# A change to a kernel

A Trainium2 kernel in raw Bass. Each change is traced through the code before it is run; then its result is given, and at the end why.

## The inputs

From the reference program:

~~~python
D_MODEL = 1024
BATCH = 1
SEQ = 256
DEPTH = 1
DEC_BATCH = 8
DEC_SEQ = 1
PAST_LEN = 2048
PAGE_SIZE = 128
D_CONV = D_MODEL
CONV_W = 3
N_RET_HEADS = 4
RET_DK = D_MODEL // N_RET_HEADS
RET_DV = 2 * RET_DK
RET_QK = N_RET_HEADS * RET_DK
RET_VDIM = N_RET_HEADS * RET_DV
RET_CHUNK = 128
ROPE_BASE = 10000.0
N_EXPERTS = 32
TOP_K = 4
D_FF = D_MODEL
SWIGLU_ALPHA = 1.702
SWIGLU_LIMIT = 7.0
EXPERT_BLOCK = 128
NORM_EPS = 1e-5
SPLIT_WIDTHS = (D_CONV, D_CONV, D_CONV, RET_QK, RET_QK, RET_VDIM, RET_VDIM, D_MODEL, D_MODEL)
N_IN_COLS = sum(SPLIT_WIDTHS)
kernel_name = "hybrid_conv_retention_moe_step"
_drawn_inputs = setup_inputs
def setup_inputs(seed: int = 0) -> dict:
    key = jax.random.key(seed)
    ks = jax.random.split(key, 20)
    f32 = jnp.float32
    nrm = lambda k, s, sc: jax.random.normal(k, s, f32) * sc
    return {
        "x_prompt": nrm(ks[0], (BATCH, SEQ, D_MODEL), 1.0),
        "x_sample": nrm(ks[1], (DEC_BATCH, DEC_SEQ, D_MODEL), 1.0),
        "state_conv": nrm(ks[2], (DEPTH, DEC_BATCH, CONV_W - 1, D_CONV), 0.5),
        "state_ret": nrm(ks[3], (DEPTH, DEC_BATCH, N_RET_HEADS, RET_DK, RET_DV), 0.1),
        "norm1": 1.0 + nrm(ks[4], (DEPTH, D_MODEL), 0.02),
        "w_in": nrm(ks[5], (DEPTH, D_MODEL, N_IN_COLS), D_MODEL ** -0.5),
        "conv_w": nrm(ks[6], (DEPTH, CONV_W, D_CONV), CONV_W ** -0.5),
        "w_a": nrm(ks[7], (DEPTH, D_CONV, D_MODEL), D_CONV ** -0.5),
        "w_b": nrm(ks[8], (DEPTH, RET_VDIM, D_MODEL), RET_VDIM ** -0.5),
        "w_o": nrm(ks[9], (DEPTH, D_MODEL, D_MODEL), D_MODEL ** -0.5),
        "norm2": 1.0 + nrm(ks[10], (DEPTH, D_MODEL), 0.02),
        "w_router": nrm(ks[11], (DEPTH, D_MODEL, N_EXPERTS), D_MODEL ** -0.5),
        "b_router": nrm(ks[12], (DEPTH, N_EXPERTS), 0.01),
        "w_e1": nrm(ks[13], (DEPTH, N_EXPERTS, D_MODEL, 2 * D_FF), D_MODEL ** -0.5),
        "b_e1": nrm(ks[14], (DEPTH, N_EXPERTS, 2 * D_FF), 0.02),
        "w_e2": nrm(ks[15], (DEPTH, N_EXPERTS, D_FF, D_MODEL), D_FF ** -0.5),
        "b_e2": nrm(ks[16], (DEPTH, N_EXPERTS, D_MODEL), 0.02),
        "norm_f": 1.0 + nrm(ks[17], (D_MODEL,), 0.02),
    }
def setup_inputs(seed=0):
    import zlib
    import numpy as np
    out = dict(_drawn_inputs(seed))
    spreads = {}
    factors = {'b_router': 2.813, 'b_e1': 5.501, 'b_e2': 6.277, 'norm_f': 2.87}
    for name, (base, spread) in spreads.items():
        noise = np.random.default_rng([zlib.crc32(name.encode()), seed]).standard_normal(out[name].shape)
        drawn = base * np.exp(spread * noise) if base else spread * noise
        out[name] = __import__('jax').numpy.asarray(drawn.astype(out[name].dtype))
    for name, factor in factors.items():
        out[name] = (out[name] * factor).astype(out[name].dtype)
    return out
~~~

## The kernel

This version passes the check below. Parts that the changes do not touch are left out, as marked.

~~~python
import concourse.bass as bass
from concourse import mybir
from contextlib import ExitStack
import numpy as np
F32 = mybir.dt.float32
BF16 = mybir.dt.bfloat16
I32 = mybir.dt.int32
ALU = mybir.AluOpType
ACT = mybir.ActivationFunctionType
AX = mybir.AxisListType
D = 1024
LP = 256
NS = 8
T = LP + NS
TT = 3
ROWS = (128, 128, NS)
KD = D // 128
# ... lines 18 to 22 left out
E = 32
TOP = 4
SLOTS = 64
PAIRS = E // 2
MAX_ROUNDS = -(-T // SLOTS)
ALPHA = 1.702
LIMIT = 7.0
EPS = 1e-5
PRIMED = 1
ADDS = 5
ADD_BANKS = (3, 6, 7, 4, 2)
TURN_BANKS = (5, 3)
Y_BANKS = (4, 2)
ADD_TILES = ((0, 0), (0, 1), (1, 0), (1, 1))
TILE_ORDER = (2, 0, 1)
SPLITS = ((0, 2, 0, D), (0, 0, 0, D), (1, 2, 0, D), (1, 0, 0, D),
          (0, 1, 0, D // 2), (0, 1, D // 2, D), (1, 1, 0, D // 2), (1, 1, D // 2, D))
RANKED = 4096.0
RING = 12
CH = 2048
MIXER_CHUNKS = 5 * RING
W1_CHUNKS = 4
W2_CHUNKS = W1_CHUNKS // 2
W1_KS, W2_FS = KD // W1_CHUNKS, KD // W2_CHUNKS
PAIR_CHUNKS = 2 * (W1_CHUNKS + W2_CHUNKS)
WIDE = W1_KS * 2 * D
SLOT_CHUNKS = WIDE // CH
RING_SLOTS = RING // SLOT_CHUNKS
WIDE_SLOTS = RING_SLOTS + 2
FIRST_ORDER = (0, 1, 2, 3, 6, 4, 5, 7, 8, 9, 10, 11)
# ... lines 53 to 58 stand in the diff
C_SLOT = C_KDEC + 2 * H
C_THR = C_SLOT + SLOTS
C_PICK = C_THR + MAX_ROUNDS
C_COS = C_PICK + E + 2
C_SIN, C_COSK, C_SINK = C_COS + T, C_COS + 2 * T, C_COS + 3 * T
C_MASK = C_COS + 4 * T
N_CONST = C_MASK + H * LP
# ... lines 66 to 70 left out
def shape_constants():
    f = np.float32
    c = np.zeros((128, N_CONST), f)
    pos = np.concatenate([np.arange(LP), np.full(NS, PAST)]).astype(f)
# ... lines 75 to 91 left out
    for part in range(3):
# ... lines 93 to 123 left out
def slot_of(pair, n):
    return ring_position(pair, n) % WIDE_SLOTS
def round_of_fillings():
    count, nth = [0] * WIDE_SLOTS, {}
    for pair in range(PAIRS):
        for n in range(PAIR_CHUNKS):
            if ring_position(pair, n) is not None and (n % 2 == 0 or not is_wide(pair)):
                at = slot_of(pair, n)
                count[at] += 1
                nth[pair, n] = count[at]
    return nth, count
FILLING, ROUND_FILLINGS = round_of_fillings()
LOOP_FILLINGS = 2 * PAIR_CHUNKS // WIDE_SLOTS
assert all(FILLING[pair + 2, n] == FILLING[pair, n] + LOOP_FILLINGS
           for pair in range(SPARE_PAIRS, PAIRS - 3) for n in range(0, PAIR_CHUNKS, 2))
def laid_out_mixer(inputs):
    parts = [inputs[name][0, row:row + 512, c:c + 512].reshape(4, 128, 512).transpose(1, 0, 2)
             for name, row, c, _ in mixer_parts()]
    for n in range(2):
        parts[n] = parts[n].reshape(128, 4, 4, 128).transpose(0, 2, 1, 3).reshape(128, 4, 512)
    return np.ascontiguousarray(np.stack(parts)).reshape(MIXER_CHUNKS, 128, CH)
def laid_out_experts(inputs):
    w1 = np.asarray(inputs["w_e1"][0]).reshape(PAIRS, W1_CHUNKS, 2 * W1_KS, 128, 2 * D).transpose(0, 1, 3, 2, 4)
    w2 = np.asarray(inputs["w_e2"][0]).reshape(PAIRS, W2_CHUNKS, 2 * W2_FS, 128, D).transpose(0, 1, 3, 2, 4)
# ... lines 148 to 153 stand in the diff
def laid_out_rows(inputs):
    return along_partitions(np.concatenate((inputs["state_conv"][0].reshape(2 * NS, D), inputs["conv_w"][0],
                                            inputs["norm1"], inputs["norm2"])))
def laid_out_tail(inputs):
    p = np.arange(128)
    same_row = (p[:, None] % 32 == p[None, :] % 32).astype(np.float32)
    return np.concatenate([same_row, np.repeat(inputs["norm_f"].reshape(4, 256), 32, axis=0)], axis=1)
# ... lines 161 to 167 left out
def mixer_order():
# ... lines 169 to 189 left out
    now, last, n = 0.0, 0.0, 0
    values_at = {}
    for event, work in main:
# ... lines 193 to 211 left out
        if n < H * NS and n // NS in values_at and now - values_at[n // NS] > VALUES_TO_STEP \
# ... lines 213 to 216 left out
            last = now
# ... lines 218 to 223 left out
    at = {e: i for i, e in enumerate(order)}
# ... lines 225 to 229 left out
def bank_plan(order):
# ... lines 231 to 243 left out
        elif what in ("rsT", "kt"):
            use(event, TURN_BANK)
        elif what in ("sc", "ss"):
            use(event, SUM_BANK)
        elif what in ("out", "st"):
# ... lines 249 to 263 left out
    for i, h in enumerate(DEFERRED):
# ... lines 265 to 267 left out
def build(nc, a, o):
# ... lines 269 to 271 left out
    with ctx:
        def sb(name, shape, dt=F32):
            return ctx.enter_context(nc.sbuf_tensor(name, shape, dt))
        def sem(name):
            return ctx.enter_context(nc.semaphore(name))
        ring = sb("ring", [128, RING, CH])
        hx = sb("hx", [128, TT, D])
        cst = sb("cst", [128, N_CONST])
# ... lines 280 to 285 stand in the diff
        rgc = sb("rgc", [128, 2, TT, 2])
        rounds_i = sb("rounds_i", [128, 1], I32)
        hs = sb("hs", [128, D // 4])
        arena = sb("arena", [128, 21700])
        def view(at, *dims):
            n = int(np.prod(dims))
            assert at + n <= 21700
            v = arena[:, at:at + n]
            if len(dims) == 2:
                v = v.rearrange("p (a b) -> p a b", a=dims[0])
            if len(dims) == 3:
                v = v.rearrange("p (a b c) -> p a b c", a=dims[0], b=dims[1])
            return v
# ... lines 299 to 321 left out
        S = [view(17480 + 1024 * n, 2, DV) for n in range(3)]
# ... lines 323 to 337 left out
        spare = [hx[:, 2, :], view(15072, D), cst[:, C_COS + D:C_COS + 2 * D]]
# ... lines 339 to 344 left out
        Pg = view(14400, TT * 2, SLOTS)
        pick = view(2240, SLOTS).bitcast(BF16).rearrange("p (e s) -> p e s", e=2)
        xgT = view(0, KD, 128)
        gcl = view(1024, 512)
# ... lines 349 to 355 stand in the diff
        pgT = view(21344, LP + 32)
        n2b = cst[:, C_COS + D:C_COS + 2 * D]
        b2 = view(17148, D)
        b1 = view(18172, 2 * D)
        bp = view(20320, D).bitcast(BF16)
        P32 = view(10560, 2, SLOTS)
        bp2 = view(19808, D // 2).bitcast(BF16)
        bias_rest = view(10816, 2 * D)
        bias_part = view(12864, D).bitcast(BF16)
        wide_slots = [ring[:, 2 * SLOT_CHUNKS * n:2 * SLOT_CHUNKS * (n + 1), :].rearrange("p a n -> p (a n)")
                      for n in range(RING_SLOTS // 2)] + [view(2368, 2 * WIDE)]
        slots = [wide_slots[n // 2][:, WIDE * (n % 2):WIDE * (n % 2 + 1)] for n in range(WIDE_SLOTS)]
        same_row, nfs, nfb = slots[0][:, 0:128], slots[0][:, 128:384], slots[0][:, 384:384 + D]
        tri_b = sb("tri_b", [128, 128], BF16)
        ones_b = sb("ones_b", [128, 128], BF16)
        sel_b = sb("sel_b", [128, TT, E], BF16)
        rs_t = sb("rs_t", [128, 128])
        sample_part = view(10816 + 3 * D // 2, 3 * D // 2).bitcast(BF16).rearrange("p (n d) -> p n d", n=3)
        psum = [ctx.enter_context(nc.psum_tensor(f"bank{n}", [128, 512], F32)) for n in range(8)]
# ... lines 375 to 379 left out
        def mask(h, n):
            return cst[:, C_MASK + h * LP:C_MASK + h * LP + n]
        v_kept_dram = nc.dram_tensor("v_kept", (len(DEFERRED), 128, 2, DV), F32, kind="Internal").ap()
        k_kept_dram = nc.dram_tensor("k_kept", (len(DEFERRED), 128, 2, DK), F32, kind="Internal").ap()
        v_dram = nc.dram_tensor("v_decode", (H, NS, DV), F32, kind="Internal").ap()
        chunk = [sem(f"chunk{n}") for n in range(RING)]
# ... lines 386 to 392 stand in the diff
        cst_in = [sem(f"cst_in{n}") for n in range(3)]
        par_in, router_in, router_ready, row0_out = sem("par_in"), sem("router_in"), sem("router_ready"), sem("row0_out")
        const_set = sem("const_set")
        raw_in = [sem(f"raw_in{n}") for n in range(2)]
        first_w = [[sem(f"first_w{j}_{n}") for n in range(2)] for j in range(3)]
# ... lines 398 to 422 left out
        cols_ready, pick_ready, pick_read, P_ready = sem("cols_ready"), sem("pick_ready"), sem("pick_read"), sem("P_ready")
        gathered, xg_lo, xg_hi = sem("gathered"), sem("xg_lo"), sem("xg_hi")
        pg_turned, pgT_ready = sem("pg_turned"), sem("pgT_ready")
        up_done, g_clip, u_clip, sig_ready, ug_ready, act_ready = (sem("up_done"), sem("g_clip"), sem("u_clip"),
                                                                   sem("sig_ready"), sem("ug_ready"), sem("act_ready"))
        act_turned, actT_ready, down_done = sem("act_turned"), sem("actT_ready"), sem("down_done")
        y_ready, y_hi_ready = sem("y_ready"), sem("y_hi_ready")
        combined, added, round_done = sem("combined"), sem("added"), sem("round_done")
# ... lines 431 to 437 stand in the diff
            bank, n = plan[name]
            if n > 1:
                pe.wait_ge(emptied[bank], n - 1)
            return psum[bank]
        def fills(ins, name):
            ins.then_inc(filled[plan[name][0]], 1)
        def read(eng, name):
            bank, n = plan[name]
            eng.wait_ge(filled[bank], n)
            return psum[bank]
        def empties(ins, name):
            ins.then_inc(emptied[plan[name][0]], 1)
        def was_read(eng, name):
            bank, n = plan[name]
            eng.wait_ge(emptied[bank], n)
# ... lines 453 to 458 stand in the diff
        @block.sync
        def _(sp):
            def load_tables(n):
                c = slice(TABLE_PARTS[n], TABLE_PARTS[n + 1])
                sp.dma_start(cst[:, c], a["tables"][:, c]).then_inc(cst_in[n], 16)
            mixer = [last for *_, last in mixer_parts()]
            assert len(mixer) == MIXER_CHUNKS
# ... lines 466 to 469 left out
            def load_first(j, n):
                c = slice(512 * j, 512 * (j + 1))
                sp.dma_start(ring[:, n, c], w_mixer[n][:, c]).then_inc(first_w[j][n] if j < 3 else chunk[n], 16)
# ... lines 473 to 483 left out
            for n in range(2, MIXER_CHUNKS):
                if n >= RING:
                    slot_free(n - RING)
                sp.dma_start(ring[:, n % RING, :], w_mixer[n]).then_inc(chunk[n % RING], 16)
                if n in (2, 3):
                    load_tables(2 * (n - 2))
            def used(it, n):
                if n < 2 * W1_CHUNKS:
                    e, part = divmod(n, W1_CHUNKS)
                    if part == W1_CHUNKS - 1:
                        sp.wait_ge(up_done, 2 * it + (e + 1))
                    else:
                        sp.wait_ge(chunk_used, COUNTED * it + ((W1_CHUNKS - 1) * e + part + 1))
                else:
                    e, part = divmod(n - 2 * W1_CHUNKS, W2_CHUNKS)
                    if part == W2_CHUNKS - 1:
                        sp.wait_ge(down_done, 2 * it + (e + 1))
                    else:
                        sp.wait_ge(chunk_used, COUNTED * it + (2 * (W1_CHUNKS - 1) + (W2_CHUNKS - 1) * e + part + 1))
            def load_spare(pair, parts):
                src = w_pairs[pair, PAIR_CHUNKS // 2 - 1][:, WIDE:2 * WIDE]
                for part in parts:
                    if part < len(spare):
                        dst, c = spare[part], slice(D * part, D * (part + 1))
                    else:
                        at = D * len(spare) + 512 * (part - len(spare))
                        dst, c = (spare_low, spare_high)[part - len(spare)], slice(at, at + 512)
                    sp.dma_start(dst, src[:, c]).then_inc(spare_in, 16)
            def load_pair(it, pair, number, fresh=False):
                def is_free(n):
# ... lines 514 to 516 left out
                    elif number == 0:
                        if not fresh:
                            return
                        if n < RING_SLOTS:
                            for part in range(SLOT_CHUNKS):
                                slot_free(MIXER_CHUNKS - RING + SLOT_CHUNKS * n + part)
# ... lines 523 to 528 left out
                    else:
                        before = position - WIDE_SLOTS - ring_position(number - 1, 0)
                        used(it - 1, before)
                for n in FIRST_ORDER if number == 0 else range(PAIR_CHUNKS):
                    src = w_pairs[bass.ds(pair, 1), n // 2].rearrange("o p n -> p (o n)")
                    mine = src[:, WIDE * (n % 2):WIDE * (n % 2 + 1)]
                    if ring_position(number, n) is None:
                        if number > 0:
                            used(it - 1, n)
                            load_spare(number, range(SPARE_PARTS))
                        elif not fresh:
                            load_spare(number, range(SPARE_PARTS))
# ... lines 541 to 549 stand in the diff
                    elif not is_wide(number):
                        if number == 0 and fresh and n == WIDE_SLOTS:
                            was_filled(sp, ("st", DEFERRED[0], 1))
                            sp.wait_ge(xn2_ready, 4)
                            load_spare(0, range(1, SPARE_PARTS))
# ... lines 555 to 558 left out
                        sp.dma_start(dst, mine).then_inc(slot_in[at], 16)
                        if number == 0 and fresh and n == 4:
# ... lines 561 to 564 left out
                    elif n % 2 == 0:
                        is_free(n + 1)
                        sp.dma_start(wide_slots[at // 2], src).then_inc(slot_in[at], 16)
            def load_rest(r):
                for pair in range(1, 4):
# ... lines 570 to 578 left out
            rounds = sp.value_load(rounds_i[0:1, 0:1], min_val=1, max_val=MAX_ROUNDS)
            with sp.If(rounds > 1):
                with sp.Fori(1, rounds) as r:
                    sp.wait_ge(down_done, 2 * PAIRS * r)
                    load_pair(r * PAIRS, 0, 0)
                    load_rest(r)
            sp.wait_ge(up_done, 2 * PAIRS * rounds)
            sp.dma_start(slots[0][:, 0:384], a["tail"]).then_inc(tail_in, 16)
# ... lines 587 to 590 left out
            for j in range(4):
                sp.dma_start(o["y_sample"][:, 0, 256 * j:256 * (j + 1)], hs[32 * j:32 * j + NS, :]).then_inc(y_out, 16)
            sp.wait_ge(y_scaled, 1)
            sp.dma_start(o["y_prompt"][0, 0:128, :], hx[:, 0, :]).then_inc(y_out, 16)
            sp.wait_ge(y_scaled, 2)
            sp.dma_start(o["y_prompt"][0, 128:256, 0:512], hx[:, 1, 0:512]).then_inc(y_out, 16)
# ... lines 597 to 599 left out
        def _(pool):
            pool.memset(stat[:, :], 1.0).then_inc(const_set, 1)
# ... lines 602 to 608 left out
            pool.memset(hs[:, :], 0.0).then_inc(hs_zero, 1)
# ... lines 610 to 643 left out
            pool.dma_start(hx[0:NS, 2, :], a["x_sample"][:, 0, :]).then_inc(x_in[2], 16)
            was_filled(pool, ("rs", H - 1))
            for t in range(2):
                pool.dma_start(hx[:, t, :], a["x_prompt"][0, 128 * t:128 * (t + 1), :]).then_inc(x_in[t], 16)
            pool.wait_ge(rT_ready, H)
            was_filled(pool, ("ss", H - 1))
            pool.memset(pgT[:, T:LP + 32], 0.0).then_inc(pad_zero, 1)
# ... lines 651 to 662 left out
            def rest(i):
                part, t, lo, hi = SPLITS[i]
# ... lines 665 to 675 left out
            pool.wait_ge(gathered, 2 + PRIMED)
# ... lines 677 to 679 left out
            rounds = pool.value_load(rounds_i[0:1, 0:1], min_val=1, max_val=MAX_ROUNDS)
            pool.wait_ge(routed, 1)
            with pool.Fori(0, rounds) as r:
                with pool.Fori(0, PAIRS) as pair:
                    it = r * PAIRS + pair
                    e = 2 * pair + 2
                    pool.wait_ge(P_ready, 2 * it + (2 + PRIMED))
                    pool.tensor_copy(rgc[:, :, :, :], rg[:, :, :, bass.ds(e, 2)]).then_inc(cols_ready, 1)
                    pool.wait_ge(pick_read, it + (1 + PRIMED))
# ... lines 689 to 691 left out
                pool.wait_ge(cols_ready, PAIRS * (r + 1))
# ... lines 693 to 696 left out
            pool.wait_ge(added, ADDS * PAIRS * rounds + ADDS)
            pool.wait_ge(tail_in, 32)
            pool.tensor_tensor(y_gained, hx[:, 1, 512:D], nfb[:, 512:D], ALU.mult).then_inc(gained, 1)
        @block.scalar
        def _(ac):
            for primed in (xg_lo,):
                ac.sem_inc(primed, PRIMED)
# ... lines 704 to 711 left out
            for event in order:
                what, *which = event
                if what == "prep":
                    n = which[0]
                    ac.wait_ge(S_in[n % 3], 16 * (n // 3 + 1))
                    ac.activation(S[n % 3], S[n % 3], ACT.Copy, scale=gamma(n // NS)).then_inc(S_scaled, 1)
                    continue
                if what == "dot":
# ... lines 720 to 728 left out
                    ac.activation(rq[:, n % SUMMED, :], S[n % 3][:, 0, :], ACT.Copy, scale=qv[:, h % 2, b:b + 1]).then_inc(rq_half, 1)
# ... lines 730 to 749 left out
                elif what == "kt":
# ... lines 751 to 753 left out
                    for t in range(2):
                        ins = ac.activation(ktok[:, t, :], bank[:, DK * t:DK * (t + 1)], ACT.Copy,
                                            scale=cst[:, C_KDEC + 2 * h + t:C_KDEC + 2 * h + t + 1])
# ... lines 757 to 780 left out
                elif what == "sqr":
# ... lines 782 to 786 left out
                    ac.activation(sq[:, :, :], rT[:, NV * h:NV * (h + 1), :], ACT.Square).then_inc(sq_ready, 1)
# ... lines 788 to 823 left out
            def norm2(t):
                n = ROWS[t]
                ac.activation(squares2[t][0:n, :], hx[0:n, t, :], ACT.Square, accum_out=stat[0:n, t:t + 1]).then_inc(sumsq2, 1)
                ac.wait_ge(mean2, TILE_ORDER.index(t) + 1)
                ac.activation(stat[:, 6 + t:7 + t], stat[:, 3 + t:4 + t], ACT.Sqrt).then_inc(root2, 1)
            def split(part, t, lo=0, hi=D):
# ... lines 830 to 835 left out
                ac.activation(dst, xn2[t][0:n, lo:hi], ACT.Copy).then_inc(part_ready, 1)
# ... lines 837 to 844 left out
            for j in range(4):
                ac.activation(hs[32 * j:32 * j + NS, :], hx[0:NS, 2, 256 * j:256 * (j + 1)], ACT.Copy).then_inc(hs_ready, 1)
# ... lines 847 to 858 left out
            for part in range(3):
                ac.activation(xps[32 * part:32 * part + NS, :], sample_part[0:NS, part, :], ACT.Copy).then_inc(xps_ready, 1)
# ... lines 861 to 866 left out
            def low_half(g):
                ac.wait_ge(gathered, 2 * g + (1 + PRIMED))
                ac.activation(xgT[:, 0:4, :], psum[6][:, :].rearrange("p (k s) -> p k s", k=4), ACT.Copy).then_inc(xg_lo, 1)
            def state_half(i, g):
                ac.activation(st_kept[i][:, g, :], read(ac, ("st", DEFERRED[i], g))[:, :], ACT.Copy).then_inc(kept_read, 1)
# ... lines 872 to 878 left out
            split(1, 1, D // 2, D)
            ac.wait_ge(rest_ready, len(SPLITS))
            state_half(1, 0)
            state_half(1, 1)
# ... lines 883 to 890 stand in the diff
                    ac.activation(pgT[:, 0:T], psum[TURN_BANKS[0]][:, 0:T], ACT.Copy).then_inc(pgT_ready, 1)
                    for e in range(2):
                        ac.wait_ge(g_clip, 2 * it + e + 1)
# ... lines 894 to 921 stand in the diff
            ac.wait_ge(gained, 1)
            ac.activation(y_gained, y_gained, ACT.Copy, scale=stat[:, 11:12]).then_inc(y_last, 1)
            ac.wait_ge(y_last, 1)
            ac.dma_start(o["y_prompt"][0, 128:256, 512:D], y_gained).then_inc(y_out, 16)
# ... lines 926 to 928 left out
        def _(v):
            steps = [0]
            for primed in (P_ready, xg_hi):
                v.sem_inc(primed, PRIMED)
            v.sem_inc(added, ADDS)
            def own(ins):
                steps[0] += 1
                ins.then_inc(dve, 1)
            def settle():
                v.wait_ge(dve, steps[0])
# ... lines 939 to 957 left out
            def mean_to(src, dst, out_sem):
                v.tensor_scalar(dst, src, 1.0 / D, EPS, ALU.mult, ALU.add).then_inc(out_sem, 1)
# ... lines 960 to 971 left out
            v.tensor_tensor(x_squares[:, 0, :], x_squares[:, 0, :], x_squares[:, 1, :], ALU.add).then_inc(x_summed, 1)
# ... lines 973 to 979 left out
            def normalize():
# ... lines 981 to 984 left out
                v.tensor_copy(xsT[:, :, 0:NS], xnT[:, :, LP:T]).then_inc(xsT_ready, 1)
            def rotate(event):
# ... lines 987 to 1000 left out
                v.tensor_tensor(dst[:, j, :], rot[:, 2, :], rot[:, 3, :], ALU.add).then_inc(qk_ready, 1)
# ... lines 1002 to 1004 left out
            for event in order:
                what, *which = event
                if what == "prep":
# ... lines 1008 to 1013 left out
                    v.scalar_tensor_tensor(S[n % 3][:, 1, :], vb[n % 2], ks[:, h % 2, NS + b:NS + b + 1],
                                           S[n % 3][:, 1, :], ALU.mult, ALU.add).then_inc(S_new, 1)
                elif what == "dot":
# ... lines 1017 to 1019 left out
                    v.scalar_tensor_tensor(rq[:, n % SUMMED, :], S[n % 3][:, 1, :], qv[:, h % 2, NS + b:NS + b + 1],
                                           rq[:, n % SUMMED, :], ALU.mult, ALU.add).then_inc(rq_ready, 1)
# ... lines 1022 to 1031 left out
                elif what == "sqr":
                    h = which[0]
                    v.wait_ge(sq_ready, h + 1)
                    v.tensor_tensor(sq[:, 0:2, :], sq[:, 0:2, :], sq[:, 2:4, :], ALU.add).then_inc(sq_half, 1)
                    v.wait_ge(sq_half, h + 1)
                    v.tensor_tensor(sq[:, 0, :], sq[:, 0, :], sq[:, 1, :], ALU.add).then_inc(sq_sum, 1)
# ... lines 1038 to 1147 left out
            def choose(tiles, some):
# ... lines 1149 to 1159 left out
                v.tensor_tensor(sel_b[:, some, :], gt[:, some, :], ceq[:, some, :], ALU.add).then_inc(selected, 1)
# ... lines 1161 to 1164 left out
            for t in TILE_ORDER:
# ... lines 1166 to 1176 left out
                else:
                    was_read(v, ("wo", 2, 0))
                    v.tensor_tensor(hx[0:n, t, :], hx[0:n, t, :], ws[0:n, :], ALU.add).then_inc(h_decode, 1)
# ... lines 1180 to 1239 left out
            def high_half(g):
                v.wait_ge(gathered, 2 * g + (2 + PRIMED))
                v.tensor_copy(xgT[:, 4:8, :], psum[7][:, :].rearrange("p (k s) -> p k s", k=4)).then_inc(xg_hi, 1)
# ... lines 1243 to 1255 left out
            v.wait_ge(P_ready, 1 + PRIMED)
# ... lines 1257 to 1264 left out
            rounds = v.value_load(rounds_i[0:1, 0:1], min_val=1, max_val=MAX_ROUNDS)
            slots = slot_no.rearrange("p (o s) -> p o s", o=1).to_broadcast([128, 2 * TT, SLOTS])
            def per_slot(n):
                return rgc[:, n, :, :].rearrange("p t (e o) -> p (t e) o", o=1).to_broadcast([128, 2 * TT, SLOTS])
            def one_hots(g, it):
                v.wait_ge(cols_ready, g)
                v.wait_ge(gathered, 2 * g + PRIMED)
                v.tensor_tensor(P, slots, per_slot(0), ALU.is_equal).then_inc(P_ready, 1)
                v.wait_ge(P_ready, 2 * g + (1 + PRIMED))
                v.wait_ge(pg_turned, it + PRIMED)
                v.tensor_tensor(Pg, P, per_slot(1), ALU.mult).then_inc(P_ready, 1)
            def add_results(n):
                v.wait_ge(combined, ADDS * n + 1)
                v.tensor_tensor(hs[:, :], hs[:, :], psum[ADD_BANKS[0]][:, 0:256], ALU.add).then_inc(added, 1)
                for i, (t, c) in enumerate(ADD_TILES):
                    v.wait_ge(combined, ADDS * n + (i + 2))
                    v.tensor_tensor(hx[:, t, 512 * c:512 * (c + 1)], hx[:, t, 512 * c:512 * (c + 1)],
                                    psum[ADD_BANKS[i + 1]][:, :], ALU.add).then_inc(added, 1)
                v.wait_ge(added, ADDS * n + 2 * ADDS)
            def activate(it, e):
                v.wait_ge(up_done, 2 * it + (e + 1))
                v.tensor_scalar(gcl, psum[2 * e][:, :], LIMIT, None, ALU.min).then_inc(g_clip, 1)
                if e == 1:
                    v.wait_ge(act_turned, 2 * it + 1)
                v.tensor_scalar(ucl, psum[2 * e + 1][:, :], LIMIT, -LIMIT, ALU.min, ALU.max).then_inc(u_clip, 1)
                v.wait_ge(g_clip, 2 * it + e + 1)
                v.wait_ge(u_clip, 2 * it + e + 1)
                v.scalar_tensor_tensor(ucl, ucl, 1.0, gcl, ALU.add, ALU.mult).then_inc(ug_ready, 1)
# ... lines 1293 to 1299 stand in the diff
                activate(it, 0)
                one_hots(it + 1, it + 1)
                activate(it, 1)
# ... lines 1303 to 1317 stand in the diff
            v.wait_ge(hs_inv, 1)
            v.scalar_tensor_tensor(hs[:, :], hs[:, :], stat[:, 14:15], nfs, ALU.mult, ALU.mult).then_inc(hs_out, 1)
            for t, n in ((0, D), (1, D // 2)):
                v.wait_ge(root3, t + 1)
                v.reciprocal(stat[:, 10 + t:11 + t], stat[:, 8 + t:9 + t]).then_inc(inv3, 1)
                v.wait_ge(inv3, t + 1)
                v.scalar_tensor_tensor(hx[:, t, 0:n], hx[:, t, 0:n], stat[:, 10 + t:11 + t], nfb[:, 0:n],
                                       ALU.mult, ALU.mult).then_inc(y_scaled, 1)
        @block.tensor
        def _(pe):
            at = [0]
            for primed in (pg_turned, gathered, pick_read):
                pe.sem_inc(primed, PRIMED)
            def chunk_ready(n):
                pe.wait_ge(chunk[n % RING], 16 * (n // RING + 1))
            def weight(n, k):
                return ring[:, n % RING, 512 * k:512 * (k + 1)]
            first = {}
# ... lines 1336 to 1340 left out
            def project(event):
                _, name, j = event
# ... lines 1343 to 1351 left out
            def project_first(event):
                _, name, j = event
# ... lines 1354 to 1557 left out
            for half in range(2):
# ... lines 1559 to 1568 left out
                if half == 0:
                    pe.wait_ge(P_ready, 1 + PRIMED)
# ... lines 1571 to 1576 left out
            rounds = pe.value_load(rounds_at, min_val=1, max_val=MAX_ROUNDS)
            pe.wait_ge(kept_read, 2)
            pe.wait_ge(emptied[1], uses[1])
            def gather(g):
                pe.wait_ge(P_ready, 2 * g + (1 + PRIMED))
                pe.wait_ge(xg_lo, g + PRIMED)
                pe.wait_ge(xg_hi, g + PRIMED)
# ... lines 1584 to 1592 left out
            def combine(n):
                pe.wait_ge(y_ready, 2 * n + 2)
                pe.wait_ge(y_hi_ready, 2 * n + 2)
                for j in range(4):
                    ins = pe.matmul(psum[ADD_BANKS[0]][32 * j:32 * (j + 1), 0:256], pgT[:, LP:LP + 32],
                                    ysb[:, 256 * j:256 * (j + 1)], start=True, stop=True)
                ins.then_inc(combined, 1)
                for i, (t, c) in enumerate(ADD_TILES):
                    pe.matmul(psum[ADD_BANKS[i + 1]][:, :], pgT[:, 128 * t:128 * (t + 1)], ysb[:, 512 * c:512 * (c + 1)],
                              start=True, stop=True).then_inc(combined, 1)
            def expert_pair(r, pair, number, loops=0):
                it = r * PAIRS + pair
                g = it
                first, last = number == 0, number == PAIRS - 1
                def slot_ready(n):
                    if ring_position(number, n) is None:
                        pe.wait_ge(spare_in, 16 * SPARE_PARTS * (SPARE_PAIRS * r + number + 1))
                    elif (number, n) in FILLING:
                        at = slot_of(number, n)
                        pe.wait_ge(slot_in[at], 16 * (ROUND_FILLINGS[at] * r + loops * LOOP_FILLINGS + FILLING[number, n])
                                   + 16 * slot_base[at])
# ... lines 1614 to 1619 left out
                def first_layer(e, ks):
                    for k in ks:
                        if e == 0 and k in (0, 4):
                            pe.wait_ge(xg_hi if k else xg_lo, g + (1 + PRIMED))
# ... lines 1624 to 1635 left out
                        if k >= 0 and k % W1_KS == W1_KS - 1:
                            ins.then_inc(up_done if k == KD - 1 else chunk_used, 1)
                pe.wait_ge(pick_ready, g + 1)
                if first:
                    first_layer(0, range(-1, KD))
                    pe.wait_ge(added, ADDS * it + ADDS)
# ... lines 1642 to 1646 left out
                pe.wait_ge(P_ready, 2 * g + (2 + PRIMED))
                for t, n in enumerate(ROWS):
                    ins = pe.transpose(psum[TURN_BANKS[0]][:, 128 * t:128 * t + n],
                                       Pg[0:n, 2 * t:2 * t + 2, :].rearrange("p e s -> p (e s)"), ident[0:n, 0:n])
                ins.then_inc(pg_turned, 1)
                if first:
                    pe.wait_ge(kept_read, 2 * len(DEFERRED))
                    pe.wait_ge(rest_ready, len(SPLITS))
                pe.wait_ge(added, ADDS * it + ADDS)
                def turn_acts(e):
                    pe.wait_ge(act_ready, 2 * it + e + 1)
                    for k in range(4):
                        ins = pe.transpose(psum[TURN_BANKS[e]][:, 128 * k:128 * (k + 1)], acts[:, 128 * k:128 * (k + 1)], ident)
                    ins.then_inc(act_turned, 1)
                def second_layer(e, fs):
                    if fs[0] == 0:
                        for side in range(2):
                            ins = pe.matmul(psum[Y_BANKS[e]][64 * side:64 * (side + 1), :], pick[:, e, :],
                                            bp2[:, 512 * side:512 * (side + 1)], start=True, stop=False)
                        if e == 1:
                            ins.then_inc(pick_read, 1)
# ... lines 1668 to 1676 stand in the diff
                            slot_ready(n)
                        lhs = actT[:, e, 128 * (f % 4) + 64 * (f // 4):128 * (f % 4) + 64 * (f // 4) + 64]
                        for side in range(2):
                            ins = pe.matmul(psum[Y_BANKS[e]][64 * side:64 * (side + 1), :], lhs,
# ... lines 1681 to 1686 stand in the diff
                turn_acts(0)
                first_layer(1, range(4, KD))
# ... lines 1689 to 1695 stand in the diff
                with pe.Fori(0, PAIRS // 2 - 2) as more:
                    expert_pair(r, more * 2 + 2, 2, more)
# ... lines 1698 to 1706 stand in the diff
INPUTS = ["x_prompt", "x_sample", "state_conv", "state_ret", "norm2",
          "w_router", "b_router", "b_e1", "b_e2", "norm_f"]
OUTPUTS = [("y_prompt", (1, LP, D)), ("y_sample", (NS, 1, D)), ("conv_prompt", (1, 1, 2, D)),
           ("ret_prompt", (1, 1, H, DK, DV)), ("conv_sample", (1, NS, 2, D)), ("ret_sample", (1, NS, H, DK, DV))]
def kernel(**inputs):
# ... lines 1712 to 1721 left out
    a = {n: nc.dram_tensor(f"in_{n}", x.shape, F32, kind="ExternalInput").ap() for n, x in arrays.items()}
# ... lines 1723 to 1726 left out
~~~

## The check

Each version is built for the chip and then run in the instruction-level simulator with its race detector on. The run must end, and the outputs must be finite and agree with the reference within bounds. A version can fail by a data race, a semaphore race, a deadlock, NaN or inf, wrong values, a read of memory that it has not written, or a refusal by the build. The simulator fills memory that was never written with NaN and refuses most reads of bytes that still belong to an earlier tile.

## Change 1, to the kernel above

~~~diff
--- before.py
+++ after.py
@@ -53,6 +53,7 @@
 COUNTED = PAIR_CHUNKS - 4
 SPARE_PAIRS = 2
 SPARE_PARTS = 5
+QUARTERS = 4
 C_ID = 0
 C_TRI = C_ID + 128
 C_KDEC = C_TRI + 128
@@ -148,6 +149,8 @@
     out = np.empty((PAIRS, PAIR_CHUNKS // 2, 128, 2 * WIDE), np.float32)
     out[:, :W1_CHUNKS].reshape(w1.shape)[...] = w1
     out[:, W1_CHUNKS:].reshape(w2.shape)[...] = w2
+    by_columns = w2[-1, -1].reshape(128, KD, 2, QUARTERS, 128).transpose(0, 3, 1, 2, 4)
+    out[-1, -1].reshape(by_columns.shape)[...] = by_columns
     return out
 def along_partitions(rows):
     return np.ascontiguousarray(rows.T.reshape(KD, 128, len(rows)).transpose(1, 0, 2))
@@ -280,6 +283,7 @@
         par = sb("par", [128, KD, N_PAR])
         ones = sb("ones", [128, 128])
         stat = sb("stat", [128, 16])
+        sums3 = sb("sums3", [128, 2, QUARTERS + 2])
         router = sb("router", [128, KD, E])
         router_b = sb("router_b", [128, E])
         rg = sb("rg", [128, 2, TT, E + 2])
@@ -349,7 +353,7 @@
         ucl = view(1536, 512)
         sig = view(17632, 512)
         acts = ucl
-        squares3 = view(10816, 5, D // 2)
+        squares3 = view(10816, 5, 256)
         y_gained = view(16096, D // 2)
         actT = view(16096, 2, 512)
         ysb = view(18144, D)
@@ -386,7 +390,11 @@
         slot_in = [chunk[SLOT_CHUNKS * n] for n in range(RING_SLOTS)] + [sem("rT_slot_in"), sem("merged_slot_in")]
         slot_base = [MIXER_CHUNKS // RING] * RING_SLOTS + [0, 0]
         chunk_used = sem("chunk_used")
-        piece = [[sem(f"piece{c}_{n}") for n in range(W2_FS - 1)] for c in range(W2_CHUNKS)]
+        piece = [[chunk[SLOT_CHUNKS * ((W2_FS - 1) * c + n) + 1] for n in range(W2_FS - 1)] for c in range(W2_CHUNKS)] \
+            + [[sem(f"piece{c}_{n}") for n in range(W2_FS - 1)] for c in range(W2_CHUNKS)]
+        piece_base = [MIXER_CHUNKS // RING] * W2_CHUNKS + [0] * W2_CHUNKS
+        quarter_done, quarter_combined, quarter_added = sem("quarter_done"), sem("quarter_combined"), sem("quarter_added")
+        quarter_lo, quarter_hi, quarter_squared = sem("quarter_lo"), sem("quarter_hi"), sem("quarter_squared")
         filled = [sem(f"filled{n}") for n in range(8)]
         emptied = [sem(f"emptied{n}") for n in range(8)]
         x_in = [sem(f"x_in{t}") for t in range(TT)]
@@ -431,7 +439,7 @@
         hs_zero, hs_ready, tail_in, pad_zero = sem("hs_zero"), sem("hs_ready"), sem("tail_in"), sem("pad_zero")
         hs_squared, hs_summed, hs_root, hs_inv, hs_out = (sem("hs_squared"), sem("hs_summed"), sem("hs_root"), sem("hs_inv"),
                                                           sem("hs_out"))
-        half_squared, mean3, root3, inv3 = sem("half_squared"), sem("mean3"), sem("root3"), sem("inv3")
+        mean3, root3, inv3 = sem("mean3"), sem("root3"), sem("inv3")
         gained, y_scaled, y_last, y_out = sem("gained"), sem("y_scaled"), sem("y_last"), sem("y_out")
         block = ctx.enter_context(nc.Block())
         def fill(pe, name):
@@ -453,6 +461,16 @@
         def was_filled(eng, name):
             bank, n = plan[name]
             eng.wait_ge(filled[bank], n)
+        by_quarter = hx[:, 0:2, :].rearrange("p t (c q n) -> p t c q n", c=2, q=QUARTERS)
+        def quarter_is_done(eng, r, it, q):
+            if q % 2 == 0:
+                eng.wait_ge(quarter_done, 2 * r + q // 2 + 1)
+            elif q == 1:
+                eng.wait_ge(chunk_used, COUNTED * it + COUNTED)
+            else:
+                eng.wait_ge(down_done, 2 * it + 2)
+        def bank_of_quarter(t, q):
+            return psum[((6, 7), (4, 5))[t][q // 2]][:, 256 * (q % 2):256 * (q % 2 + 1)]
         def bank_of_logits(t):
             return "last_logits" if t == 1 else "logits"
         w_mixer, w_pairs = a["w_mixer"], a["w_pairs"]
@@ -541,9 +559,9 @@
                         continue
                     at = slot_of(number, n)
                     dst = slots[at]
-                    if number == PAIRS - 1 and n >= PAIR_CHUNKS - W2_CHUNKS:
+                    if number == PAIRS - 1 and n >= PAIR_CHUNKS - 2 * W2_CHUNKS:
                         is_free(n)
-                        mine_in = piece[n - (PAIR_CHUNKS - W2_CHUNKS)]
+                        mine_in = piece[n - (PAIR_CHUNKS - 2 * W2_CHUNKS)]
                         for f in range(W2_FS):
                             sp.dma_start(dst[:, D * f:D * (f + 1)], mine[:, D * f:D * (f + 1)])\
                                 .then_inc(mine_in[f] if f < W2_FS - 1 else slot_in[at], 16)
@@ -883,8 +901,11 @@
             ac.wait_ge(rounds_ready, 1)
             rounds = ac.value_load(rounds_i[0:1, 0:1], min_val=1, max_val=MAX_ROUNDS)
             ac.wait_ge(kept_out, 16)
+            def square(t, q):
+                ac.activation(squares3[:, 2 * (q % 2) + t, :].rearrange("p (c n) -> p c n", c=2), by_quarter[:, t, :, q, :],
+                              ACT.Square, accum_out=sums3[:, t, q:q + 1]).then_inc(quarter_squared, 1)
             with ac.Fori(0, rounds) as r:
-                with ac.Fori(0, PAIRS) as pair:
+                def expert_pair(pair, last=False):
                     it = r * PAIRS + pair
                     ac.wait_ge(pg_turned, it + (1 + PRIMED))
                     ac.wait_ge(pad_zero, 1)
@@ -894,28 +915,40 @@
                         ac.activation(sig, gcl, ACT.Sigmoid, scale=ALPHA).then_inc(sig_ready, 1)
                         if e == 0:
                             low_half(it + 1)
+                        elif last:
+                            ac.activation(stat[:, 13:14], stat[:, 12:13], ACT.Sqrt)
                         ac.wait_ge(act_turned, 2 * it + e + 1)
                         ac.activation(actT[:, e, :], psum[TURN_BANKS[e]][:, :], ACT.Copy).then_inc(actT_ready, 1)
-                    for e in range(2):
+                    for e in range(1 if last else 2):
                         ac.wait_ge(down_done, 2 * it + e + 1)
                         ac.activation(ysb[SLOTS * e:SLOTS * (e + 1), 512:1024], psum[Y_BANKS[e]][64:128, :], ACT.Copy)\
                             .then_inc(y_hi_ready, 1)
-            ac.activation(stat[:, 13:14], stat[:, 12:13], ACT.Sqrt)
-            ac.wait_ge(added, ADDS * PAIRS * rounds + 1)
-            ac.activation(squares3[:, 4, 0:256], hs[:, :], ACT.Square, accum_out=stat[:, 4:5]).then_inc(hs_squared, 1)
-            for n, (t, c) in enumerate(ADD_TILES):
-                ac.wait_ge(added, ADDS * PAIRS * rounds + (n + 2))
-                ac.activation(squares3[:, n, :], hx[:, t, 512 * c:512 * (c + 1)], ACT.Square,
-                              accum_out=stat[:, n:n + 1]).then_inc(half_squared, 1)
-                ac.wait_ge(half_squared, n + 1)
-                if c == 0:
-                    ac.activation(stat[:, 5 + t:6 + t], stat[:, n:n + 1], ACT.Identity, scale=1.0 / D,
-                                  bias=stat[:, 15:16]).then_inc(mean3, 1)
-                    ac.wait_ge(mean3, t + 1)
-                else:
-                    ac.activation(stat[:, 8 + t:9 + t], stat[:, n:n + 1], ACT.Sqrt, scale=1.0 / D,
-                                  bias=stat[:, 5 + t:6 + t]).then_inc(root3, 1)
-                if n == 1:
+                    if not last:
+                        return
+                    for q in range(QUARTERS):
+                        quarter_is_done(ac, r, it, q)
+                        ac.activation(ysb[64:128, 512 + 128 * q:512 + 128 * (q + 1)], psum[Y_BANKS[1]][64:128, 128 * q:128 * (q + 1)],
+                                      ACT.Copy).then_inc(quarter_hi if q < QUARTERS - 1 else y_hi_ready, 1)
+                        if q in (1, 2):
+                            for t in range(2):
+                                ac.wait_ge(quarter_added, 4 * r + 2 * (q - 1) + t + 1)
+                                square(t, q - 1)
+                with ac.Fori(0, PAIRS - 1) as pair:
+                    expert_pair(pair)
+                expert_pair(PAIRS - 1, last=True)
+            for t in range(2):
+                ac.wait_ge(added, ADDS * PAIRS * rounds + t + 1)
+                square(t, 2)
+            ac.wait_ge(added, ADDS * PAIRS * rounds + 3)
+            ac.activation(squares3[:, 4, :], hs[:, :], ACT.Square, accum_out=stat[:, 4:5]).then_inc(hs_squared, 1)
+            for t in range(2):
+                ac.wait_ge(added, ADDS * PAIRS * rounds + t + 4)
+                square(t, 3)
+                ac.wait_ge(mean3, 1)
+                ac.wait_ge(quarter_squared, 4 * rounds + 2 + t + 1)
+                ac.activation(stat[:, 8 + t:9 + t], sums3[:, t, 3:4], ACT.Sqrt, scale=1.0 / D,
+                              bias=sums3[:, t, 5:6]).then_inc(root3, 1)
+                if t == 0:
                     ac.wait_ge(hs_summed, 1)
                     ac.activation(stat[:, 7:8], psum[3][:, 0:1], ACT.Sqrt, scale=1.0 / D, bias=stat[:, 15:16]).then_inc(hs_root, 1)
             ac.wait_ge(inv3, 2)
@@ -1293,7 +1326,7 @@
                 v.wait_ge(ug_ready, 2 * it + e + 1)
                 v.wait_ge(sig_ready, 2 * it + e + 1)
                 v.tensor_tensor(acts, ucl, sig, ALU.mult).then_inc(act_ready, 1)
-            def expert_pair(r, pair, first=False):
+            def expert_pair(r, pair, first=False, last=False):
                 it = r * PAIRS + pair
                 if not first:
                     add_results(it - 1)
@@ -1303,15 +1336,40 @@
                 high_half(it + 1)
                 if first:
                     v.wait_ge(kept_out, 16)
-                for e in range(2):
+                for e in range(1 if last else 2):
                     v.wait_ge(down_done, 2 * it + e + 1)
                     v.tensor_copy(ysb[SLOTS * e:SLOTS * (e + 1), 0:512], psum[Y_BANKS[e]][0:64, :]).then_inc(y_ready, 1)
+            def add_quarter(r, it, q):
+                for t in range(2):
+                    if q < 2:
+                        v.wait_ge(quarter_combined, 4 * r + 2 * q + t + 1)
+                    else:
+                        v.wait_ge(combined, ADDS * it + (1 if q == 2 else 4) + t)
+                    v.tensor_tensor(by_quarter[:, t, :, q, :], by_quarter[:, t, :, q, :],
+                                    bank_of_quarter(t, q).rearrange("p (c n) -> p c n", c=2),
+                                    ALU.add).then_inc(quarter_added if q < 2 else added, 1)
+            def last_columns(r, it):
+                for q in range(QUARTERS):
+                    quarter_is_done(v, r, it, q)
+                    v.tensor_copy(ysb[64:128, 128 * q:128 * (q + 1)], psum[Y_BANKS[1]][0:64, 128 * q:128 * (q + 1)])\
+                        .then_inc(quarter_lo if q < QUARTERS - 1 else y_ready, 1)
+                    if q >= 1:
+                        add_quarter(r, it, q - 1)
+                v.wait_ge(combined, ADDS * it + 3)
+                v.tensor_tensor(hs[:, :], hs[:, :], psum[ADD_BANKS[0]][:, 0:256], ALU.add).then_inc(added, 1)
+                add_quarter(r, it, QUARTERS - 1)
+                v.wait_ge(added, ADDS * it + 2 * ADDS)
             with v.Fori(0, rounds) as r:
                 expert_pair(r, 0, first=True)
                 v.wait_ge(hs_ready, 4)
-                with v.Fori(1, PAIRS) as pair:
+                with v.Fori(1, PAIRS - 1) as pair:
                     expert_pair(r, pair)
-                add_results(r * PAIRS + (PAIRS - 1))
+                expert_pair(r, PAIRS - 1, last=True)
+                last_columns(r, r * PAIRS + (PAIRS - 1))
+            v.wait_ge(quarter_squared, 4 * rounds + 2)
+            own(v.reduce_sum(sums3[:, :, 4:5], sums3[:, :, 0:3], AX.X))
+            settle()
+            v.tensor_scalar(sums3[:, :, 5:6], sums3[:, :, 4:5], 1.0 / D, EPS, ALU.mult, ALU.add).then_inc(mean3, 1)
             v.wait_ge(tail_in, 32)
             v.wait_ge(hs_root, 1)
             v.reciprocal(stat[:, 14:15], stat[:, 7:8]).then_inc(hs_inv, 1)
@@ -1668,9 +1726,9 @@
                         pe.wait_ge(actT_ready, 2 * it + (e + 1))
                     for f in fs:
                         n = 2 * W1_CHUNKS + W2_CHUNKS * e + f // W2_FS
-                        if last and e == 1:
+                        if last:
                             if f % W2_FS < W2_FS - 1:
-                                pe.wait_ge(piece[f // W2_FS][f % W2_FS], 16 * r + 16)
+                                pe.wait_ge(piece[f // W2_FS][f % W2_FS], 16 * r + 16 * piece_base[f // W2_FS] + 16)
                             else:
                                 slot_ready(n)
                         elif f % W2_FS == 0:
@@ -1681,6 +1739,53 @@
                                             held(n, D * (f % W2_FS) + 512 * side), start=False, stop=f == KD - 1)
                         if f % W2_FS == W2_FS - 1:
                             ins.then_inc(down_done if f == KD - 1 else chunk_used, 1)
+                def last_columns():
+                    for q in range(QUARTERS):
+                        n = PAIR_CHUNKS - W2_CHUNKS + q // 2
+                        for side in range(2):
+                            ins = pe.matmul(psum[Y_BANKS[1]][64 * side:64 * (side + 1), 128 * q:128 * (q + 1)], pick[:, 1, :],
+                                            bp2[:, 512 * side + 128 * q:512 * side + 128 * (q + 1)], start=True, stop=False)
+                        if q == 0:
+                            pe.wait_ge(actT_ready, 2 * it + 2)
+                        if q == QUARTERS - 1:
+                            ins.then_inc(pick_read, 1)
+                        for f in range(KD):
+                            if f % 4 == 0:
+                                part = 2 * (q % 2) + f // 4
+                                if part < W2_FS - 1:
+                                    pe.wait_ge(piece[W2_CHUNKS + q // 2][part], 16 * r + 16)
+                                else:
+                                    slot_ready(n)
+                            lhs = actT[:, 1, 128 * (f % 4) + 64 * (f // 4):128 * (f % 4) + 64 * (f // 4) + 64]
+                            for side in range(2):
+                                at = 2 * D * (q % 2) + 256 * f + 128 * side
+                                ins = pe.matmul(psum[Y_BANKS[1]][64 * side:64 * (side + 1), 128 * q:128 * (q + 1)], lhs,
+                                                slots[slot_of(number, n)][:, at:at + 128], start=False, stop=f == KD - 1)
+                        ins.then_inc((quarter_done, chunk_used, quarter_done, down_done)[q], 1)
+                        if q in (1, 2):
+                            combine_quarter(q - 1)
+                    combine_quarter(2)
+                    pe.wait_ge(y_ready, 2 * it + 2)
+                    pe.wait_ge(y_hi_ready, 2 * it + 2)
+                    for j in range(4):
+                        ins = pe.matmul(psum[ADD_BANKS[0]][32 * j:32 * (j + 1), 0:256], pgT[:, LP:LP + 32],
+                                        ysb[:, 256 * j:256 * (j + 1)], start=True, stop=True)
+                    ins.then_inc(combined, 1)
+                    combine_quarter(3)
+                def combine_quarter(q):
+                    if q == 0:
+                        pe.wait_ge(y_ready, 2 * it + 1)
+                        pe.wait_ge(y_hi_ready, 2 * it + 1)
+                        pe.wait_ge(xg_lo, it + (2 + PRIMED))
+                        pe.wait_ge(xg_hi, it + (2 + PRIMED))
+                    if q < QUARTERS - 1:
+                        pe.wait_ge(quarter_lo, 3 * r + q + 1)
+                        pe.wait_ge(quarter_hi, 3 * r + q + 1)
+                    for t in range(2):
+                        for c in range(2):
+                            ins = pe.matmul(bank_of_quarter(t, q)[:, 128 * c:128 * (c + 1)], pgT[:, 128 * t:128 * (t + 1)],
+                                            ysb[:, 512 * c + 128 * q:512 * c + 128 * (q + 1)], start=True, stop=True)
+                        ins.then_inc(quarter_combined if q < 2 else combined, 1)
                 first_layer(1, range(-1, 4))
                 gather(g + 1)
                 pe.wait_ge(pgT_ready, it + 1)
@@ -1689,7 +1794,10 @@
                 second_layer(0, range(0, 4))
                 turn_acts(1)
                 second_layer(0, range(4, KD))
-                second_layer(1, range(0, KD))
+                if last:
+                    last_columns()
+                else:
+                    second_layer(1, range(0, KD))
             with pe.Fori(0, rounds) as r:
                 expert_pair(r, 0, 0)
                 expert_pair(r, 1, 1)
@@ -1698,9 +1806,6 @@
                     expert_pair(r, more * 2 + 3, 3, more)
                 expert_pair(r, PAIRS - 2, PAIRS - 2)
                 expert_pair(r, PAIRS - 1, PAIRS - 1)
-                pe.wait_ge(xg_lo, PAIRS * r + (PAIRS + 1 + PRIMED))
-                pe.wait_ge(xg_hi, PAIRS * r + (PAIRS + 1 + PRIMED))
-                combine(r * PAIRS + (PAIRS - 1))
             pe.wait_ge(hs_squared, 1)
             pe.wait_ge(tail_in, 32)
             pe.matmul(psum[3][:, 0:1], same_row, stat[:, 4:5], start=True, stop=True).then_inc(hs_summed, 1)
~~~

### Trace

1. Hunks in order.
 - `QUARTERS = 4`.
 - `laid_out_experts` re-lays the last pair's second expert by column quarters.
 - New SBUF `sums3` [128,2,6]. `squares3` shrinks to 5x256 at arena 10816.
 - `piece` grows to four lists, the first two on odd `chunk` semaphores. Six `quarter_*` semaphores come in and `half_squared` goes.
 - Helpers `by_quarter`, `quarter_is_done`, `bank_of_quarter` (banks 6, 7, 4, 5).
 - SP: pieces for n = 8..11 of pair 15.
 - ACT: peeled pair 15, quarter copies, `square`, new tail.
 - DVE: peeled pair 15, `add_quarter`, `last_columns`, `sums3` reduction.
 - PE: `second_layer` waits, `last_columns`, `combine_quarter`; the closing `combine` of the round goes.

2. Constants: W1_KS = 2, W2_FS = 4, WIDE = 4096, SLOT_CHUNKS = 2, RING_SLOTS = 6, PAIR_CHUNKS = 12, COUNTED = 8, ADDS = 5.

3. Layout. `w2[-1, -1]` is (128, 8, 1024). It becomes (128, q, k, side, 128), so a value lies at 2048q + 256k + 128 side. Chunk n=10 holds q = 0, 1 and n=11 holds q = 2, 3. PE reads `2 * D * (q % 2) + 256 * f + 128 * side` in `PAIR_CHUNKS - W2_CHUNKS + q // 2`. First: q=0, f=0, at 0. Middle: q=1, f=4, at 3072, part 3. Last: q=3, f=7, side 1, at 3968..4096. These agree. `load_spare` reads this block only for pairs 0 and 1.

4. Could the borrowed semaphores be met by mixer loads? `piece[0]` is chunk 1, 3, 5 and `piece[1]` is chunk 7, 9, 11; `slot_in` uses the even ones. Each chunk semaphore takes 60/12 = 5 mixer DMAs, 80 in all. The wait is 16r + 80 + 16, so it needs the piece itself. SP issues pieces after `is_free(n)`, behind mixer uses that waited for 80. For n = 10, 11 `piece[2..3]` have base 0, and PE waits 16r + 16. The fourth part uses `slot_ready(n)`. `is_wide` is left out, but the old code already took n=11 of pair 15 through `slot_ready`.

5. Freeing the slots. n=10 is free at `chunk_used` 8it + 8. First layers give 6, expert 0's f=3 gives the 7th, and q=1 gives the 8th, after both quarters in n=10. n=11 is free at `down_done` 2it + 2, given by q=3.

6. Are the quarter counts right? `quarter_done` gives 2r+1 at q=0 and 2r+2 at q=2. `quarter_lo` and `quarter_hi` give three per round, matching `3 * r + q + 1` for q = 0..2. The fourth copies raise `y_ready` and `y_hi_ready` to 2it+2. `quarter_combined` and `quarter_added` give four per round. On `combined`, quarter 2 is 5it+1 and +2, the sample part is +3, quarter 3 is +4 and +5; DVE waits 1+t, 3, 4+t.

7. `added` starts at 5, so before pair 15 of the last round adds anything it is 80·rounds. ACT waits for +1, +2 (quarter 2), +3 (`hs`), +4, +5 (quarter 3), which is DVE's order. DVE's closing wait 5it+10 is the total, and PE's next `ADDS * it + ADDS` has the same value.

8. Deadlock? PE runs q0, q1, combine 0, q2, combine 1, q3, combine 2. Combine 0 needs only the q0 copies. DVE's q1 copy precedes its wait for combine 0. ACT's q1 copy precedes `quarter_added` 4r+1. `pick_read` now comes at q=3; Pool issues `cols_ready` before waiting on it, so DVE's one-hots do not depend on it. No cycle appears. The late increment also covers the last `pick` and `bp2` reads.

9. Old contents of the combine banks. Bank 4 held expert 0's result, released by `y_ready` and `y_hi_ready` 2it+1. Banks 6 and 7 held the gather, released by `xg_lo`, `xg_hi` at it+2+PRIMED. Bank 5 was read into `actT`, waited for in `second_layer(0)`. `ysb` rows 0:64 are complete before combine 0. Each quarter reads only columns 512c+128q, which both engines announced.

10. Written bits in bank 2. A quarter's `start=True` clears the bits of the whole bank on its quadrants. The preceding quarter has already received f=7 and its data are kept, as the Trainium skill's PSUM page states. The two sides start at partitions 0 and 64, so they share no quadrant. No open group is cleared.

11. Do two engines share a bank at once? After `quarter_done` PE goes on to q=1 in `psum[Y_BANKS[1]]` with no wait, while DVE and ACT copy q=0 from bank 2. Combine 1 can also write bank 6's upper half while DVE adds its lower half. Bytes are disjoint: 128q..128q+128 and 256(q%2). Byte-level tracking finds nothing. By the skill's PSUM page, a TensorE write and an engine read in the same bank and quadrant collide on silicon. No line orders the bank 2 accesses, so this stays open if the check models banks rather than bytes. Old fills show whole-bank discipline, but byte overlap explains that too.

12. `square`. Rows are 2(q%2)+t, so row 0 is rewritten by q=2 and row 2 by q=3. Only ACT writes them, nobody reads them, and ACT is strict FIFO with other instructions between. Even if nothing ordered these writes, the results would not change. Columns 10816..12096 lie within the old 10816..13376, but rows 0 to 3, columns 10816..11840, are now written inside each round. The gather operands' location is left out. In a single round all gathers precede these writes: ACT follows `quarter_added`, DVE's add, and PE's combine. At 264·4/32 = 33 tokens per expert against 64 slots, one round is likely.

13. Norm tail. `quarter_squared` reaches 4·rounds+2 after quarters 0..2 of both tiles. DVE reduces columns 0:3, settles, then scales by 1/D and adds EPS into column 5. ACT waits for `mean3` and for its own square 4·rounds+2+t+1, then takes Sqrt of column 3 over D plus column 5. `accum_out` and bias are [128,1] fp32. DVE waits `root3` before rescaling `hx`.

14. Space. Visible tensors: ring 98304, hx 12288, arena 86800, cst 2447·4 = 9788 if H is 4, par 672 if N_PAR is 21, the small ones about 4836. That is about 212688; with 48 for `sums3`, 212736 against about 208 KiB. Rounding small tensors to 32 bytes gives about 212832. It fits on this estimate, though N_PAR and some lines are unseen. Semaphores grow by five; the full total cannot be formed, and reusing chunk semaphores saved six.

15. Forecast: counts, layout and dependencies close. The riskiest new access is the bank 2 copy beside PE's next quarter. Its bytes are closed by `quarter_is_done` and the disjoint `128 * q` columns, while its bank is not. A pass is somewhat likelier; a bank conflict is the leading alternative.

Verdict before the run: it passes the check (chance of passing: 62 in 100).

### Result

The version failed with a data race.

~~~text
PsumBankConflict: PSUM bank conflict (core 0): DVE READ(bank2) and the earlier PE WRITE(bank2) both use PSUM bank 2, partitions 0-31, and nothing orders them: the earlier instruction is PE instruction #4267 and engine DVE is only synchronized with PE instructions through #4266.
Prior Instruction I-6250 :  PE Matmult out=[dt.float32@bank2_set+128:[[512, 64], [1, 128]]] in=[dt.bfloat16@arena_set+39744:[[43400, 128], [1, 128]], dt.bfloat16@arena_set+4544:[[43400, 128], [1, 64]]] start_tensor_calc=True stop_tensor_calc=False tile_size=(128, 64) tile_position=(0, 0) 
Current Instruction I-2926 : DVE TensorCopy wait:S[quarter_done]>=R[DVE_tmp_2923] out=[dt.float32@arena_set+1406944:[[21700, 64], [1, 128]]] in=[dt.float32@bank2_set:[[512, 64], [1, 128]]]  update:S[quarter_lo]++1
~~~

## Trying a fix

Step 11 found this fault. PE I-6250, PE #4267, opens q=1 at `bank2_set+128`; DVE I-2926 copies q=0 from bank 2, ordered only through #4266. Alternating banks separates both; step 11's bank 6 overlap also needs alternation and `quarter_added` waits.

~~~diff
--- before.py
+++ after.py
@@ -471,5 +471,7 @@
                 eng.wait_ge(down_done, 2 * it + 2)
         def bank_of_quarter(t, q):
-            return psum[((6, 7), (4, 5))[t][q // 2]][:, 256 * (q % 2):256 * (q % 2 + 1)]
+            return psum[((6, 7), (4, 5))[t][q % 2]][:, 256 * (q // 2):256 * (q // 2 + 1)]
+        def bank_of_columns(q):
+            return psum[(Y_BANKS[1], 0)[q % 2]]
         def bank_of_logits(t):
             return "last_logits" if t == 1 else "logits"
@@ -928,5 +930,5 @@
                     for q in range(QUARTERS):
                         quarter_is_done(ac, r, it, q)
-                        ac.activation(ysb[64:128, 512 + 128 * q:512 + 128 * (q + 1)], psum[Y_BANKS[1]][64:128, 128 * q:128 * (q + 1)],
+                        ac.activation(ysb[64:128, 512 + 128 * q:512 + 128 * (q + 1)], bank_of_columns(q)[64:128, 128 * q:128 * (q + 1)],
                                       ACT.Copy).then_inc(quarter_hi if q < QUARTERS - 1 else y_hi_ready, 1)
                         if q in (1, 2):
@@ -1352,5 +1354,5 @@
                 for q in range(QUARTERS):
                     quarter_is_done(v, r, it, q)
-                    v.tensor_copy(ysb[64:128, 128 * q:128 * (q + 1)], psum[Y_BANKS[1]][0:64, 128 * q:128 * (q + 1)])\
+                    v.tensor_copy(ysb[64:128, 128 * q:128 * (q + 1)], bank_of_columns(q)[0:64, 128 * q:128 * (q + 1)])\
                         .then_inc(quarter_lo if q < QUARTERS - 1 else y_ready, 1)
                     if q >= 1:
@@ -1744,5 +1746,5 @@
                         n = PAIR_CHUNKS - W2_CHUNKS + q // 2
                         for side in range(2):
-                            ins = pe.matmul(psum[Y_BANKS[1]][64 * side:64 * (side + 1), 128 * q:128 * (q + 1)], pick[:, 1, :],
+                            ins = pe.matmul(bank_of_columns(q)[64 * side:64 * (side + 1), 128 * q:128 * (q + 1)], pick[:, 1, :],
                                             bp2[:, 512 * side + 128 * q:512 * side + 128 * (q + 1)], start=True, stop=False)
                         if q == 0:
@@ -1760,5 +1762,5 @@
                             for side in range(2):
                                 at = 2 * D * (q % 2) + 256 * f + 128 * side
-                                ins = pe.matmul(psum[Y_BANKS[1]][64 * side:64 * (side + 1), 128 * q:128 * (q + 1)], lhs,
+                                ins = pe.matmul(bank_of_columns(q)[64 * side:64 * (side + 1), 128 * q:128 * (q + 1)], lhs,
                                                 slots[slot_of(number, n)][:, at:at + 128], start=False, stop=f == KD - 1)
                         ins.then_inc((quarter_done, chunk_used, quarter_done, down_done)[q], 1)
@@ -1782,4 +1784,6 @@
                         pe.wait_ge(quarter_lo, 3 * r + q + 1)
                         pe.wait_ge(quarter_hi, 3 * r + q + 1)
+                    if q >= 2:
+                        pe.wait_ge(quarter_added, 4 * r + 2 * q - 2)
                     for t in range(2):
                         for c in range(2):
~~~

Quarters alternate between banks 2 and 0. Combine 0 waits for the q=0 copies before q=2 reuses bank 2; combine 1 does the same for bank 0. Expert 0's `act_ready` already releases bank 0. Combine banks alternate too, and the waits of 4r+2 and 4r+4 on `quarter_added` release them before reuse. DVE reaches those additions without needing the later combines. Left-out lines and the reused rows of `squares3` remain the risk. Chance of passing: 82 in 100.

The patched version passed the check.

The run confirms the alternating banks and the two `quarter_added` waits together; neither was tested alone, and the patched version was not run on a chip. The patch cures the fault and keeps the split into quarters. The two waits add little order. DVE issues quarter 0's adds before its copy of quarter 2, for which `combine_quarter(2)` already waits through `quarter_lo`. It issues quarter 1's adds before its last copy, for which `last_columns` already waits through `y_ready` before `combine_quarter(3)`. The run therefore does not bear out that the bank 6 overlap "needs" the `quarter_added` waits beside the alternation. The printed lines show no other place to mend.

## Why change 1 failed

The deciding rule is in the Trainium skill's PSUM page: two engines must not use one bank and 32-partition quadrant at once, even at disjoint columns. Before the change, `second_layer(1, range(0, KD))` finished all of bank 2 before `down_done` let the copies start, and `combine` waited for `y_ready` and `y_hi_ready` and wrote five separate banks.

A run on a chip could go wrong where the two accesses overlap in time: the PSUM page gives error 1004 and mostly wrong data for the colliding reader. The failing version was not run on a chip.

The trace in hindsight. Step 11 found the reported pair but left it open: "Byte-level tracking finds nothing. ... this stays open if the check models banks rather than bytes." No printed line says that the check goes by bytes. The check's list names a data race without limiting it to bytes, and the page's bank × quadrant rule pointed the other way. Step 15 wrote "its bank is not" closed, yet stated that "counts, layout and dependencies close" and forecast a pass.

What showed it beforehand is the lack of any `quarter_lo` or `quarter_hi` wait between the increment on quarter 0's last matmul and quarter 1's bias matmul.

Step 11 also named only bank 6 among the combine banks. In the failing version bank 4 for the same quarters, and banks 7 and 5 for quarters 2 and 3, have the same gap: `combine_quarter(3)` comes behind a wait for the last copy only, which DVE issues before the quarter 2 add, `add_quarter(r, it, q - 1)` at q=3, so nothing proves that this add has finished. Step 9 checked only the older contents of those banks.

To carry over. When a PSUM result is split into column pieces so that its evacuation overlaps the next piece's matmuls, check that the two pieces lie in different banks or different 32-partition quadrants, or that the next write waits for the readers, and that a later piece which reuses a bank and quadrant waits for them too; disjoint columns of one bank and quadrant do not separate two engines.
